# A change to a kernel

A Trainium2 kernel in Tile for eight cores. Each change is traced through the code before it is run; then its result is given, and at the end why.

## The inputs

From the reference program:

~~~python
D_MODEL = 1024
BATCH = 1
SEQ = 256
DEPTH = 4
N_MIXERS = 3
N_A = (DEPTH + 2) // N_MIXERS
N_B = (DEPTH + 1) // N_MIXERS
N_C = DEPTH // N_MIXERS
DA_HEADS = 8
DA_HEAD_DIM = 64
DA_QK = 2 * DA_HEADS * DA_HEAD_DIM
DA_V = DA_HEADS * 2 * DA_HEAD_DIM
HG_EXPAND = 128
HG_HEADS = D_MODEL // HG_EXPAND
HG_KDIM = HG_EXPAND
HG_VDIM = D_MODEL // HG_HEADS
HG_FDIM = HG_HEADS * HG_KDIM
HG_CHUNK = 64
SW_Q_HEADS = 16
SW_KV_HEADS = 2
SW_HEAD_DIM = 64
SW_GROUP = SW_Q_HEADS // SW_KV_HEADS
SW_WINDOW = 128
SW_IN = SW_Q_HEADS * SW_HEAD_DIM + 2 * SW_KV_HEADS * SW_HEAD_DIM
N_BUCKETS = 32
MAX_DISTANCE = 128
N_BIAS_HEADS = 16
BLOCK = 128
D_FF = 4 * D_MODEL
PLE_DIM = 256
ALPHA = (2 * DEPTH) ** 0.25
BETA = (8 * DEPTH) ** -0.25
LN_EPS = 1e-5
RMS_EPS = 1e-6
kernel_name = "hybrid_diffattn_hgrn2_swa_sink_trunk"
_drawn_inputs = setup_float32
def setup_float32(seed: int = 0) -> dict:
    key = jax.random.key(0)
    ks = jax.random.split(key, 24)
    f32 = jnp.float32
    D = D_MODEL
    def nrm(k, shape, scale):
        return jax.random.normal(k, shape, f32) * scale
    return {
        "x": nrm(ks[0], (BATCH, SEQ, D), 1.0),
        "p": nrm(ks[1], (DEPTH, BATCH, SEQ, PLE_DIM), 1.0),
        "rel_bias": nrm(ks[2], (N_BUCKETS, N_BIAS_HEADS), 0.5),
        "hg_lower_bound": nrm(ks[3], (DEPTH, HG_FDIM), 0.1),
        "da_w_in": nrm(ks[4], (N_A, D, 2 * DA_QK + DA_V), D ** -0.5),
        "da_lambda": nrm(ks[5], (N_A, 4, DA_HEAD_DIM), 0.1),
        "da_subln": 1.0 + nrm(ks[6], (N_A, 2 * DA_HEAD_DIM), 0.02),
        "da_w_out": nrm(ks[7], (N_A, DA_V, D), DA_V ** -0.5 * BETA),
        "hg_w_in": nrm(ks[8], (N_B, D, 2 * HG_FDIM + 2 * D), D ** -0.5),
        "hg_gnorm": 1.0 + nrm(ks[9], (N_B, HG_VDIM), 0.02),
        "hg_w_out": nrm(ks[10], (N_B, D, D), D ** -0.5 * BETA),
        "sw_w_in": nrm(ks[11], (N_C, D, SW_IN), D ** -0.5),
        "sw_sinks": nrm(ks[12], (N_C, SW_Q_HEADS), 0.5),
        "sw_w_out": nrm(ks[13], (N_C, SW_Q_HEADS * SW_HEAD_DIM, D), (SW_Q_HEADS * SW_HEAD_DIM) ** -0.5 * BETA),
        "ln_g": 1.0 + nrm(ks[14], (DEPTH, 2, D), 0.02),
        "ln_b": nrm(ks[15], (DEPTH, 2, D), 0.02),
        "w_up": nrm(ks[16], (DEPTH, D, D_FF), D ** -0.5),
        "w_down": nrm(ks[17], (DEPTH, D_FF, D), D_FF ** -0.5 * BETA),
        "w_ple": nrm(ks[18], (DEPTH, PLE_DIM, D), PLE_DIM ** -0.5 * 0.5),
        "w_ple_gate": nrm(ks[19], (DEPTH, D, D), D ** -0.5),
    }
def setup_float32(seed=0):
    import zlib
    import numpy as np
    out = dict(_drawn_inputs(seed))
    spreads = {}
    factors = {'hg_lower_bound': 8.0, 'da_subln': 8.0, 'hg_gnorm': 21.524, 'sw_sinks': 8.0}
    for name, (base, spread) in spreads.items():
        noise = np.random.default_rng([zlib.crc32(name.encode()), seed]).standard_normal(out[name].shape)
        drawn = base * np.exp(spread * noise) if base else spread * noise
        out[name] = jnp.asarray(drawn.astype(out[name].dtype))
    for name, factor in factors.items():
        out[name] = (out[name] * factor).astype(out[name].dtype)
    return out
def setup_inputs():
    return {k: jnp.asarray(v).astype(jnp.bfloat16) for k, v in setup_float32(0).items()}
~~~

## The kernel

This version passes the check below. Parts that the changes do not touch are left out, as marked.

~~~python
import math
import ml_dtypes
import numpy as np
import concourse.bass as bass
from concourse import mybir
BF = mybir.dt.bfloat16
F32 = mybir.dt.float32
AF = mybir.ActivationFunctionType
ALU = mybir.AluOpType
AX = mybir.AxisListType
GROUPS = [list(range(8))]
DEPTH = 4
ALPHA = (2 * DEPTH) ** 0.25
LN_EPS = 1e-5
RMS_EPS = 1e-6
NEG = -1e30
A_HI = float(np.float32(ALPHA).astype(ml_dtypes.bfloat16))
A_LO = ALPHA - A_HI
ALL = ("core_a", "core_b", "hbm")
LEVELS = (1, 2, 4, 8, 16, 32, 64)
def input_shard_spec():
    return {
        "rel_bias": (None, ALL),
        "hg_lower_bound": (None, ALL),
        "da_w_out": (None, ALL, None),
        "hg_w_out": (None, ALL, None),
        "sw_w_out": (None, ALL, None),
        "sw_sinks": (None, ALL),
        "w_up": (None, None, ALL),
        "w_down": (None, ALL, None),
        "w_ple": (None, None, ALL),
        "w_ple_gate": (None, None, ALL),
    }
def _buckets():
    n = np.arange(256)
    nf = np.maximum(n, 1).astype(np.float32)
    large = 16 + (np.log(nf / np.float32(16)) / np.float32(math.log(8.0)) * np.float32(16)).astype(np.int32)
    return np.where(n < 16, n, np.minimum(large, 31))
def _constants():
    bf = ml_dtypes.bfloat16
    eye = np.eye(128, dtype=np.float32)
    onehot = np.zeros((32, 384), np.float32)
    bk = _buckets()
    for x in range(256):
        onehot[bk[255 - x], x] = 1.0
    a = np.concatenate([eye[::-1], eye * A_HI, eye * A_LO], axis=1)
    s = np.arange(128)[:, None]
    masks, spans = [], []
    for m in LEVELS[:6]:
        t = np.array([t for t in range(128) if (t // m) % 2 == 1])[None, :]
        masks.append(((s // m) % 2 == 0) & (s // (2 * m) == t // (2 * m)))
    masks.append(eye > 0)
    j, t = np.arange(128)[:, None], np.arange(128)[None, :]
    for m in LEVELS:
        mid = (t // (2 * m)) * 2 * m + m
        left = (t < mid) & (j > t) & (j < mid)
        right = (t >= mid) & (j >= mid) & (j <= t)
        spans.append(left | right)
    spans += [j > t, j <= t]
    b = np.concatenate(masks + spans, axis=1).astype(np.float32)
    return eye.astype(bf), onehot.astype(bf), a.astype(bf), b.astype(bf)
STREAMS = (
    "000000000010b010b00100b00111100011111bb010001111101110110010000000001111bb0111000111101110010bb000000011111111"
    "0011000100111100000bb00000000111000000000011111111111bb111111111111111bb10000000000111110100101111000111000100"
    "011111111000000000100010001011000bb0011110000000000001100001011111000bb0110011000011100001bb111111111111bb1111"
    "10111111111110000000000111001100111000101111101000000000000000000000000011111111111101111110001111111111110000"
    "bb0bb0bb011100011bbb1111100010111000001111001111100000000000000000011111101111110110110111bb010000000010011111"
    "010001111001111bb10000111111000100bb1000011010000000001bb11000010000000000011011111111111011000111111111111110"
    "10010001111100001111001001110001001111010000000011100000000110001111111111011100110011010111000000000001111000"
    "10111111111100000011101100111000011000010000000010000111101011111111111110000001100001111111111101001000010111"
    "11001000111011110000111001000110111011"
)
WARM = (
    "00005200000000000000000000200000000000000010000000000006000000000000002000600000000000000000000000000050000000"
    "20000000000000000000000001000000000000000000000000000000000000000000000000000000000200000000000000700000000700"
    "00000000000050000000000100000000000000000000000000000000003000000000000000300000000000000000000000000000000010"
    "00030000000000001000000400000000000500000000000000000000001000000000000000000000000010000000000000000000000000"
    "00000000010000000000000004000000000000b00000000000300000000000000000005000000000000000000000000000000000040020"
    "00000000000000000000003000000000000000000000000000000000000000000000000000000000000000000000000000000000000000"
    "00030000000000000000200000000007000000000020000000000000000000000000000000000000000000100040000000000000020200"
    "00000000000000000040000000000001000000000000000000010000000000000000000000000000000000000000000000000000000000"
    "00000000000000006000300000000000000000"
)
class Cols(float):
    def __new__(cls, n, c):
        self = super().__new__(cls, n * max(0.027, c / 2300))
        self.n, self.c = n, c
        return self
def in_order(prog):
    pos = {s: 0 for s in prog}
    order = []
    for c, f in zip(STREAMS, WARM):
        s = "bg" if c == "b" else int(c)
        eng, cost, fn, r, w, lat, bk, unit, rel = prog[s][pos[s]]
        pos[s] += 1
        order.append((fn, bk, int(f, 17), (s, eng, 0.0, float(cost), r, w)))
    assert all(pos[s] == len(prog[s]) for s in prog)
    return order
def kernel(tc, ins, outs):
    nc = tc.nc
    V, S, T, DMA = nc.vector, nc.scalar, nc.tensor, nc.sync
    out = outs[0]
    with (
        tc.sbuf_pool(name="wts", bufs=1) as wp,
        tc.sbuf_pool(name="act", bufs=1) as ap,
        tc.psum_pool(name="ps", bufs=1) as pp,
    ):
        id_np, oh_np, ca_np, cb_np = _constants()
        id_d, oh_d = nc.inline_tensor(id_np, name="const_i"), nc.inline_tensor(oh_np, name="const_o")
        ca_d, cb_d = nc.inline_tensor(ca_np, name="const_a"), nc.inline_tensor(cb_np, name="const_b")
        pid_v = nc.vector.partition_id()
        def bank(b, i, name, dtype=F32):
            return pp.tile([128, 512 if dtype == F32 else 1024], dtype, name=name, tag=f"b{b}p{i}")
        S.preload_act_table_set("natural_log_exp_and_others")
        ident = wp.tile([128, 128], BF, name="ident")
        onehot = wp.tile([32, 384], BF, name="onehot")
        ca = wp.tile([128, 384], BF, name="ca")
        cb = wp.tile([128, 512 + 9 * 128], BF, name="cb")
        x_sb = [ap.tile([128, 1024], BF, name="x_sb", tag=f"ex1{b}") for b in range(2)]
        flip, a_hi, a_lo = ca[:, 0:128], ca[:, 128:256], ca[:, 256:384]
        rb = wp.tile([32, 2], BF, name="rb")
        lnrows = wp.tile([128, 128], BF, name="lnrows")
        misc = wp.tile([7, 128], BF, name="misc")
        lam_in = wp.tile([128, 2, 4, 64], BF, name="lam_in")
        sink = wp.tile([128, 2], BF, name="sink")
        p_sb = [wp.tile([128, 2, 256], BF, name=f"p{l}") for l in range(DEPTH)]
        win, wout, up, down, gate, ple = {}, {}, {}, {}, {}, {}
        ready = {}
        chain = []
        clock = [1.4]
        def load(out, in_, cost, key=None, pace=0):
            d = DMA.dma_start(out=out, in_=in_)
            if pace:
                tc.add_manual_dep(d.ins, chain[-pace].ins.name, mybir.DependencyInfo(mybir.DependencyClass.Sync, mybir.DependencyReason.DATA), reason="paced load")
            chain.append(d)
            clock[0] += max(cost + 0.15, 1.35) if pace == 2 else cost * 1.05
            if key:
                ready[key] = clock[0] + 0.5
        def cols(l, src, a, c0, n, key=None, pace=0):
            load(win[l][:, :, c0 : c0 + n], src.rearrange("(k p) n -> p k n", p=128)[:, :, bass.ds(a[0] + (pid_sp * a[1] if a[2] == 1 else (pid_sp // a[2]) * a[1]), n)], 1.46, key, pace)
        wout_src = {0: ins["da_w_out"][0], 1: ins["hg_w_out"][0], 2: ins["sw_w_out"][0], 3: ins["da_w_out"][1]}
        def load_rest(l, pace):
            load(wout[l][:], wout_src[l], 0.77, f"wo{l}", pace)
            us = ins["w_up"][l].rearrange("(k p) n -> p k n", p=128)
            ds_ = ins["w_down"][l].rearrange("(k p) n -> p k n", p=128)
            for h in range(4):
                load(up[l][:, 2 * h : 2 * h + 2, :], us[:, 2 * h : 2 * h + 2, :], 0.77, f"up{l}", pace)
            for h in range(4):
                load(down[l][:, h : h + 1, :], ds_[:, h : h + 1, :], 0.77, f"down{l}", pace)
            load(gate[l][:], ins["w_ple_gate"][l].rearrange("(k p) n -> p k n", p=128), 1.46, f"gate{l}", pace)
            load(ple[l][:], ins["w_ple"][l].rearrange("(k p) n -> p k n", p=128), 0.37, f"ple{l}", pace)
            load(p_sb[l][:], ins["p"][l, 0].rearrange("(h q) d -> q h d", q=128), 0.42, f"p{l}", pace)
        for l in range(DEPTH):
            win[l] = wp.tile([128, 8, 512 if l == 1 else 384], BF, name=f"win{l}")
            wout[l] = wp.tile([128, 1024], BF, name=f"wout{l}")
            up[l] = wp.tile([128, 8, 512], BF, name=f"up{l}")
            down[l] = wp.tile([128, 4, 1024], BF, name=f"down{l}")
            gate[l] = wp.tile([128, 8, 128], BF, name=f"gate{l}")
            ple[l] = wp.tile([128, 2, 128], BF, name=f"ple{l}")
        for o_, i_ in (
            (rb[:], ins["rel_bias"][:, :]),
            (onehot[:], oh_d[:]),
            (ident[:], id_d[:]),
        ):
            S.dma_start(out=o_, in_=i_)
        load(x_sb[0][:], ins["x"][0, 0:128, :], 0.8, "x0")
        pid_sp = nc.sync.partition_id()
        for a in range(2):
            cols(0, ins["da_w_in"][0], (a * 1024, 128, 1), a * 128, 128, f"w0i{a}")
        load(x_sb[1][:], ins["x"][0, 128:256, :], 0.8, "x1")
        for o_, i_ in (
            (ca[:], ca_d[:]),
            (lnrows[0:64, :], ins["ln_g"].rearrange("l s (c p) -> (l s c) p", p=128)),
            (lnrows[64:128, :], ins["ln_b"].rearrange("l s (c p) -> (l s c) p", p=128)),
            (lam_in[:].rearrange("p a b c -> p (a b c)"), ins["da_lambda"].rearrange("a b c -> (a b c)").partition_broadcast(128)),
        ):
            DMA.dma_start(out=o_, in_=i_)
        scratch = nc.dram_tensor("bias_scratch", [2, 2, 384], BF)
        tsb = wp.tile([2, 2, 384], BF, name="tsb")
        V.memset(tsb[:], NEG)
        bias_da = wp.tile([128, 2, 256], BF, name="bias_da")
        bias_sw = wp.tile([128, 2, 256], BF, name="bias_sw")
        tab = bank(1, 3, "tab")
        junk = wp.tile([128, 256], BF, name="junk")
        V.memset(junk[:], 0.0)
        warm = bank(0, 3, "warm")
        for _ in range(4):
            T.matmul(warm[:, 0:256], junk[:, 0:128], junk[:], start=True, stop=True)
        T.matmul(tab[0:2, 0:384], rb[:], onehot[:], start=True, stop=True)
        for _ in range(3):
            T.matmul(warm[:, 0:256], junk[:, 0:128], junk[:], start=True, stop=True)
        S.copy(tsb[:, 0, 0:256], tab[0:2, 0:256])
        S.copy(tsb[:, 1, 128:256], tab[0:2, 128:256])
        S.dma_start(out=scratch[:, :, :], in_=tsb[:])
        cols(0, ins["da_w_in"][0], (2048, 128, 1), 256, 128, "w0i2")
        for i, t in enumerate((bias_da, bias_sw)):
            base = scratch[0, i, 0:256]
            DMA.dma_start(out=t[:], in_=bass.AP(tensor=base.tensor, offset=base.offset, ap=[[1, 128], [768, 2], [1, 256]]))
        load(misc[0:2, :], ins["da_subln"][:, :], 0.02)
        load(misc[2:3, :], ins["hg_gnorm"][:, :], 0.02)
        load(misc[3:7, :], ins["hg_lower_bound"][:, :], 0.02)
        load(sink[:], ins["sw_sinks"][0].partition_broadcast(128), 0.06)
        ready.update({"x0": 3.5, "w0i0": 5.9, "w0i1": 7.3, "x1": 8.0, "w0i2": 9.6, "bias": 9.6, "biasw": 10.0, "lam": 9.0, "misc": 9.8})
        clock[0] = 9.8
        load_rest(0, 2)
        load(cb[:], cb_d[:], 1.0, "cb", 2)
        for a in (1, 0, 3, 2):
            cols(1, ins["hg_w_in"][0], (a * 1024, 128, 1), a * 128, 128, f"w1i{a}", 2)
        load_rest(1, 2)
        cols(2, ins["sw_w_in"][0], (0, 128, 1), 0, 128, "w2i0", 2)
        cols(2, ins["sw_w_in"][0], (1024, 64, 4), 128, 64, "w2i1", 2)
        cols(2, ins["sw_w_in"][0], (1152, 64, 4), 256, 64, "w2i2", 2)
        load_rest(2, 2)
        for a in range(3):
            cols(3, ins["da_w_in"][1], (a * 1024, 128, 1), a * 128, 128, f"w3i{a}", 2)
        load_rest(3, 2)
        PE, DV, AC, PO = "pe", "dve", "act", "pool"
        prog = {0: [], 1: [], "bg": []}
        R = {}
        def O(st, eng, cost, fn, r=(), w=(), lat=None, bk=None, unit=False, rel=None):
            prog[st].append((eng, cost, fn, tuple(r), tuple(w), 0.18 if lat is None else lat, bk, unit, rel))
        def mmc(n, c):
            return Cols(n, c)
        ones_ln = wp.tile([128, 128], BF, name="ones_ln")
        ones_dv = wp.tile([128, 128], BF, name="ones_dv")
        V.memset(ones_ln[:], 1.0 / 1024)
        V.memset(ones_dv[:], 1.0 / 128)
        eps_rms = wp.tile([128, 1], F32, name="eps_rms")
        V.memset(eps_rms[:], RMS_EPS)
        eps_ln = wp.tile([128, 1], F32, name="eps_ln")
        V.memset(eps_ln[:], LN_EPS)
        one = wp.tile([128, 1], F32, name="one")
        V.memset(one[:], 1.0)
        par = wp.tile([128, 135], F32, name="par")
        parb = wp.tile([128, 128], BF, name="parb")
        def par_t():
            ps = R["par"]
            T.transpose(ps[:, 0:128], lnrows[:], ident[:])
            T.transpose(ps[:, 128:135], misc[:], ident[0:7, 0:7])
        def ln_gb(l, s):
            c = l * 16 + s * 8
            return par[:, c : c + 8], par[:, 64 + c : 64 + c + 8]
        lam_init = {l: 0.8 - 0.6 * math.exp(-0.3 * l) for l in (0, 3)}
        subln = {l: wp.tile([128, 1], F32, name=f"subln{l}") for l in (0, 3)}
        neglam = {l: wp.tile([128, 1], F32, name=f"neglam{l}") for l in (0, 3)}
        lprod = wp.tile([128, 4, 64], F32, name="lprod")
        lsum = wp.tile([128, 4], F32, name="lsum")
        lexp = wp.tile([128, 4], F32, name="lexp")
        lv = lam_in[:].rearrange("p j (a c) d -> p (j a) c d", c=2)
        def lam_a():
            V.tensor_tensor(lprod[:], lv[:, :, 0, :], lv[:, :, 1, :], ALU.mult)
            V.tensor_reduce(lsum[:], lprod[:], AX.X, ALU.add)
        def lam_b():
            for j, l in enumerate((0, 3)):
                V.scalar_tensor_tensor(neglam[l][:], lexp[:, 2 * j + 1 : 2 * j + 2], -lam_init[l], lexp[:, 2 * j : 2 * j + 1], ALU.add, ALU.subtract)
        lbm = wp.tile([128, 1], F32, name="lbm")
        lbe = wp.tile([128, 4], F32, name="lbe")
        lbs = wp.tile([128, 1], F32, name="lbs")
        lbr = wp.tile([128, 1], F32, name="lbr")
        gnh = wp.tile([128, 1], F32, name="gnh")
        fc1 = wp.tile([128, 1], F32, name="fc1")
        fc2 = wp.tile([128, 1], F32, name="fc2")
        nfc2 = wp.tile([128, 1], F32, name="nfc2")
        sinkf = wp.tile([128, 2], F32, name="sinkf")
        negsink = wp.tile([128, 2], F32, name="negsink")
        def par_e():
            ps = R["par"]
            V.tensor_copy(par[:], ps[:, 0:135])
            V.tensor_copy(parb[:], ps[:, 0:128])
            for j, l in enumerate((0, 3)):
                V.tensor_scalar(subln[l][:], par[:, 128 + j : 129 + j], 1.0 - lam_init[l], None, ALU.mult)
        def par_h():
            V.tensor_copy(gnh[:], par[:, 130:131])
            V.tensor_reduce(lbm[:], par[:, 131:135], AX.X, ALU.max, negate=True)
            S.activation(lbe[:], par[:, 131:135], AF.Exp, bias=lbm[:], accum_out=lbs[:])
            V.tensor_copy(sinkf[:], sink[:])
            V.tensor_scalar(negsink[:], sinkf[:], -1.0, None, ALU.mult)
        def par_h2():
            V.reciprocal(lbr[:], lbs[:])
            V.tensor_tensor(fc1[:], lbr[:], lbe[:, 1:2], ALU.mult)
            V.tensor_scalar(fc2[:], fc1[:], -1.0, 1.0, ALU.mult, ALU.add)
            V.tensor_scalar(nfc2[:], fc2[:], -1.0, None, ALU.mult)
        O("bg", DV, 0.7, lam_a, ["lam"], ["lama"])
        O("bg", AC, 0.1, lambda: S.activation(lexp[:], lsum[:], AF.Exp), ["lama"], ["lamb"])
        O("bg", DV, 0.15, lam_b, ["lamb"], ["lambda"])
        O("bg", PE, 0.15, par_t, ["misc"], ["parps"], bk=("par", (1, 1), "parps", BF), unit=True)
        O("bg", DV, 0.6, par_e, ["parps"], ["par"])
        O("bg", DV, 0.6, par_h, ["par"], ["parh"])
        O("bg", DV, 0.6, par_h2, ["parh"], ["parh2"])
        hT = {}
        for b in range(2):
            def x_t(b=b):
                hT[b] = ap.tile([128, 8, 128], BF, name="hT", tag=f"hT{b}")
                for k in range(8):
                    T.transpose(R[b, "xps"][:, k * 128 : (k + 1) * 128], x_sb[b][:, k * 128 : (k + 1) * 128], ident[:])
            def x_e(h, b=b):
                (V.tensor_copy if h == 0 else S.copy)(hT[b][:, 4 * h : 4 * h + 4, :].rearrange("p a b -> p (a b)"), R[b, "xps"][:, 512 * h : 512 * h + 512])
            O(b, PE, 0.6, x_t, ["x%d" % b], ["xps%d" % b], bk=((b, "xps"), (b, 3), "xps", BF))
            O(b, DV, 0.35, lambda x_e=x_e: x_e(0), ["xps%d" % b], ["xa%d" % b])
            O(b, AC, 0.5, lambda x_e=x_e: x_e(1), ["xps%d" % b, "xa%d" % b], [f"hT{b}0", f"hT{b}1"])
        qz = {}
        for b in range(2):
            for m in range(2):
                qz[b, m] = wp.tile([128, 128], BF, name=f"qz{b}{m}")
                nc.gpsimd.memset(qz[b, m][:], 0.0)
        vz = wp.tile([128, 2, 2, 128], BF, name="vz")
        nc.gpsimd.memset(vz[:], 0.0)
        ple5, biasU, biasG = {}, {}, {}
        def background(l):
            pT = ap.tile([128, 2, 256], BF, name=f"pT{l}", tag="pT")
            ple5[l] = wp.tile([128, 256], F32, name=f"ple5_{l}")
            biasU[l] = wp.tile([128, 4], F32, name=f"biasU{l}")
            biasG[l] = wp.tile([128, 1], F32, name=f"biasG{l}")
            def t():
                ps = R["pps"]
                for k in range(2):
                    for h in range(2):
                        T.transpose(ps[:, (k * 2 + h) * 128 : (k * 2 + h + 1) * 128], p_sb[l][:, h, k * 128 : (k + 1) * 128], ident[:])
            def m():
                for k in range(2):
                    T.matmul(R["pleps"][:, 0:256], ple[l][:, k, :], pT[:, k, :], start=k == 0, stop=k == 1)
            def u():
                for c in range(4):
                    for k in range(8):
                        j = 64 + l * 16 + k
                        T.matmul(R["bups"][:, c : c + 1], up[l][:, k, c * 128 : (c + 1) * 128], parb[:, j : j + 1], start=k == 0, stop=k == 7)
            def g():
                for k in range(8):
                    j = 64 + l * 16 + 8 + k
                    T.matmul(R["bgps"][:, 4:5], gate[l][:, k, :], parb[:, j : j + 1], start=k == 0, stop=k == 7)
            O("bg", PE, mmc(32, 1), u, [f"up{l}", "par"], ["bu"], bk=("bups", (1, 1), "bups", F32), unit=True)
            O("bg", DV, 0.1, lambda: V.tensor_copy(biasU[l][:], R["bups"][:, 0:4]), ["bu"], [f"biasU{l}"])
            O("bg", PE, mmc(8, 1), g, [f"gate{l}", "par"], ["bgp"], bk=("bgps", (1, 1), "bgps", F32), unit=True)
            O("bg", DV, 0.1, lambda: V.tensor_scalar(biasG[l][:], R["bgps"][:, 4:5], -1.0, None, ALU.mult), ["bgp"], [f"biasG{l}"])
            O("bg", PE, 0.3, t, [f"p{l}"], ["pps"], bk=("pps", (1, 1), "pps", BF), unit=True)
            O("bg", AC, 0.5, lambda: S.copy(pT[:].rearrange("p a b -> p (a b)"), R["pps"][:, 0:512]), ["pps"], [f"pT{l}"])
            O("bg", PE, mmc(2, 256), m, [f"pT{l}", f"ple{l}"], ["plep"], bk=("pleps", (1, 1), "pleps", F32), unit=True)
            O("bg", AC, 0.3, lambda: S.copy(ple5[l][:], R["pleps"][:, 0:256]), ["plep"], [f"ple5{l}"])
        cc_now = {}
        def send(b, key, names, dst, src, size=0.365, **pattern):
            def fn():
                cc, sem, d = cc_now["cc"], cc_now["sems"].pop(0), dst()
                inc = cc.remote_dma_broadcast_einops(d, src(), remote_sem=sem, **pattern)
                cc.wait_inc(sem, inc, acquire=[d])
            O(b, PO, 0.1, fn, names, [key], lat=str(size))
        def nt(b, name, shape, dt):
            R[b, name] = t = ap.tile(shape, dt, name=name, tag=f"{name}{b}")
            return t
        def evict(b, i, bk):
            def fn():
                h = i // 2
                if i % 2 == 0:
                    nt(b, f"part{h}", [128, 8, 4, 16], BF)
                o = R[b, f"part{h}"][:, :, 2 * (i % 2) : 2 * (i % 2) + 2, :].rearrange("p s f t -> p f s t")
                src = R[b, "pp", i][:, 0:256].rearrange("p (f s t) -> p f s t", f=2, s=8)
                (V.tensor_copy if i % 2 == 0 else S.copy)(o, src)
            O(b, DV if i % 2 == 0 else AC, 0.33 if i % 2 == 0 else 0.27, fn, [f"pp{b}{i}"], [f"part{b}{i}"], rel=(b, bk))
            if i % 2 == 1:
                h = i // 2
                send(b, f"recv{b}{h}", [f"part{b}{i - 1}", f"part{b}{i}"], lambda: dsts[b, "recv", h][:], lambda: R[b, f"part{h}"][:].rearrange("p s f t -> p s (f t)"), rearrange="R p S c -> S p R c")
        def sum_norm(b, l, s):
            gc, bc = ln_gb(l, s)
            gcol = gc.unsqueeze(2).to_broadcast([128, 8, 16])
            bcol = bc.unsqueeze(2).to_broadcast([128, 8, 16])
            def z(h):
                return R[b, "sum", h][:, 0:64].rearrange("p (f t) -> p f t", t=16)
            def total(h):
                ps = R[b, "sum", h]
                own = R[b, "own"][:, 4 * h : 4 * h + 4, :].rearrange("p f t -> p (f t)")
                T.matmul(ps[:, 0:64], a_hi, own, start=True, stop=False)
                T.matmul(ps[:, 0:64], a_lo, own, start=False, stop=False)
                for r in range(8):
                    T.matmul(ps[:, 0:64], ident[:], dsts[b, "recv", h][:, r, :], start=False, stop=r == 7)
            def zcopy(h):
                S.copy(nt(b, f"z1{h}", [128, 4, 16], BF)[:], z(h))
                S.activation(nt(b, f"z2{h}", [128, 4, 16], BF)[:], z(h), AF.Square)
            def stats(h):
                for i in range(2):
                    for f in range(4):
                        T.matmul(R[b, "st"][:, 16 * i : 16 * i + 16], ones_ln[:], R[b, f"z{i + 1}{h}"][:, f, :], start=h + i + f == 0, stop=h + i + f == 5)
            def mean():
                S.activation(nt(b, "m2", [128, 16], F32)[:], R[b, "st"][:, 0:16], AF.Square)
                S.copy(nt(b, "mean", [128, 16], F32)[:], R[b, "st"][:, 0:16])
            def var():
                m2, (t, v) = R[b, "m2"], (nt(b, n_, [128, 16], F32) for n_ in ("vt", "var"))
                V.tensor_tensor(t[:], R[b, "st"][:, 16:32], m2[:], ALU.max)
                V.tensor_tensor(v[:], t[:], m2[:], ALU.subtract)
            def center():
                zc = nt(b, "zc", [128, 8, 16], F32)
                zg = nt(b, "zg", [128, 8, 16], F32)
                for h in range(2):
                    V.tensor_tensor(zc[:, 4 * h : 4 * h + 4, :], z(h), R[b, "mean"][:].unsqueeze(1).to_broadcast([128, 4, 16]), ALU.subtract)
                V.tensor_tensor(zg[:], zc[:], gcol, ALU.mult)
            def rstd():
                ln_, rs = nt(b, "lnv", [128, 16], F32), nt(b, "rs", [128, 16], F32)
                S.activation(ln_[:], R[b, "var"][:], AF.Ln, bias=eps_ln[:])
                S.activation(rs[:], ln_[:], AF.Exp, scale=-0.5)
            def scale(h):
                V.tensor_tensor(nt(b, f"nrm{h}", [128, 4, 16], BF)[:], R[b, "zg"][:, 4 * h : 4 * h + 4, :], R[b, "rs"][:].unsqueeze(1).to_broadcast([128, 4, 16]), ALU.mult)
            def own():
                t = nt(b, "own", [128, 8, 16], BF)
                for h in range(2):
                    V.tensor_tensor(t[:, 4 * h : 4 * h + 4, :], R[b, f"nrm{h}"][:], bcol[:, 4 * h : 4 * h + 4, :], ALU.add)
            for h in range(2):
                O(b, PE, mmc(10, 64), lambda h=h: total(h), [f"recv{b}{h}", f"own{b}"], [f"sum{b}{h}"], bk=((b, "sum", h), (b, 2 + h), "sum", F32))
                O(b, AC, 0.22, lambda h=h: zcopy(h), [f"sum{b}{h}"], [f"z{b}{h}"])
            for h in range(2):
                O(b, PE, mmc(8, 16), lambda h=h: stats(h), [f"z{b}{h}"], [f"st{b}{h}"], **(dict(bk=((b, "st"), (b, 0), "st", F32)) if h == 0 else {}))
            O(b, AC, 0.16, mean, [f"st{b}1"], [f"mean{b}"], lat=0.1)
            O(b, DV, 0.3, var, [f"mean{b}"], [f"var{b}"])
            O(b, AC, 0.45, rstd, [f"var{b}"], [f"rstd{b}"], lat=0.14)
            O(b, DV, 0.6, center, [f"var{b}"], [f"zc{b}"], lat=0.1)
            for h in range(2):
                O(b, DV, 0.13, lambda h=h: scale(h), [f"rstd{b}", f"zc{b}"], [f"nrm{b}{h}"])
                send(b, f"h{s}{b}{h}", [f"nrm{b}{h}"], lambda h=h: dsts[b, "h0", h][:] if s == 0 else dsts[b, "h1"][:, h, :, :], lambda h=h: R[b, f"nrm{h}"][:].rearrange("p f t -> p (f t)"), repeat="R p c -> S p R c")
            if s == 0:
                O(b, DV, 0.26, own, [f"nrm{b}1"], [f"own{b}"])
        kT, vv = {}, {}
        def qkv_mm(b, l, ps, c, i, h=None):
            t = slice(0, 128) if h is None else slice(64 * h, 64 * h + 64)
            for k in range(8):
                T.matmul(ps[:, i * 128 + t.start : i * 128 + t.stop], win[l][:, k, c : c + 128], hT[b][:, k, t], start=k == 0, stop=k == 7)
        def take_own(b):
            def fn():
                R[b, "own"] = ap.tile([128, 8, 16], BF, name="own", tag=f"own{b}")
                V.tensor_copy(R[b, "own"][:], hT[b][:, :, bass.ds(pid_v * 16, 16)])
            O(b, DV, 0.1, fn, [f"hT{b}0", f"hT{b}1"], [f"own{b}"])
        def attention(b, l):
# ... lines 429 to 434 left out
            if b == 0:
                kT[l] = wp.tile([128, 256], BF, name=f"kT{l}")
                vv[l] = vz if sw else wp.tile([128, 2, 128], BF, name=f"vv{l}")
                if sw:
                    O("bg", DV, 0.4, lambda: V.tensor_copy(win[l][:, :, 192:256], win[l][:, :, 128:192]), ["w2i1"], ["w2k"])
            bias = bias_sw if sw else bias_da
            def mm_q(h):
                qkv_mm(b, l, R[b, "q"], 0, 0, h)
            def mm_k(h):
                qkv_mm(b, l, R[b, "k"], 128, 0, h)
            def mm_v():
                for k in range(8):
                    T.matmul(R[b, "v"][:, 0:dv], hT[b][:, k, :], win[l][:, k, 256 : 256 + dv], start=k == 0, stop=k == 7)
            def e_v():
                if sw:
                    S.copy(vz[:, 0, b, 0:64], R[b, "v"][:, 0:64])
                    S.copy(vz[:, 1, b, 64:128], R[b, "v"][:, 0:64])
                else:
                    S.copy(vv[l][:, b, :], R[b, "v"][:, 0:128])
            def e_q(m):
                S.activation(qz[b, m][64 * m : 64 * m + 64, :], R[b, "q"][64 * m : 64 * m + 64, 0:128], AF.Copy, scale=0.125)
            def bias_mm():
                T.matmul(R[b, "sc", 0][:, 0:nk], flip, bias[:, 0, ko:256], start=True, stop=False)
            def score(m):
                if m == 1:
                    R[b, "sc", 1] = bank(b, 0, "sc1")
                    T.matmul(R[b, "sc", 1][:, 0:nk], flip, bias[:, 1, ko:256], start=True, stop=False)
                T.matmul(R[b, "sc", m][:, 0:nk], qz[b, m][:], kT[l][:, 0:nk], start=False, stop=True)
            def mx(m):
                R[b, "mx", m] = t = ap.tile([128, 1], F32, name=f"mx{m}", tag=f"mx{m}{b}")
                V.tensor_reduce(t[:], R[b, "sc", m][:, 0:nk], AX.X, ALU.max, negate=True)
                if sw:
                    R[b, "mx", m] = t2 = ap.tile([128, 1], F32, name=f"mxs{m}", tag=f"mxs{m}{b}")
                    V.tensor_tensor(t2[:], t[:], negsink[:, m : m + 1], ALU.min)
            def ex(m):
                R[b, "e", m] = e = ap.tile([128, 256], BF, name=f"e{m}", tag=f"e{m}{b}")
                R[b, "es", m] = es = ap.tile([128, 1], F32, name=f"es{m}", tag=f"es{m}{b}")
                if sw:
                    R[b, "sk", m] = sk = ap.tile([128, 1], F32, name=f"sk{m}", tag=f"sk{m}{b}")
                    S.activation(sk[:], sinkf[:, m : m + 1], AF.Exp, bias=R[b, "mx", m][:])
                S.activation(e[:, 0:nk], R[b, "sc", m][:, 0:nk], AF.Exp, bias=R[b, "mx", m][:], accum_out=es[:])
            def diag(m):
                R[b, "dg", m] = dg = ap.tile([128, 128], BF, name=f"dg{m}", tag=f"dg{m}{b}")
                r_ = ap.tile([128, 1], F32, name=f"rec{m}", tag=f"rec{m}{b}")
                den = R[b, "es", m]
                if sw:
                    den = ap.tile([128, 1], F32, name=f"den{m}", tag=f"den{m}{b}")
                    V.tensor_tensor(den[:], R[b, "es", m][:], R[b, "sk", m][:], ALU.add)
                V.reciprocal(r_[:], den[:])
                if sw or m == 0:
                    V.tensor_scalar(dg[:], ident[:], r_[:], None, ALU.mult)
                else:
                    V.tensor_scalar(dg[:], ident[:], r_[:], neglam[l][:], ALU.mult, ALU.mult)
            def tr():
                if nb > 2:
                    R[b, "pt", 1] = bank(b, 2, "aT1")
                for kb in range(b + 1):
                    for m in range(2):
                        i = m * (b + 1) + kb if sw else kb
                        T.matmul(R[b, "pt", i // 2][:, (i % 2) * 128 : (i % 2) * 128 + 128], R[b, "e", m][:, kb * 128 : (kb + 1) * 128], R[b, "dg", m][:], start=sw or m == 0, stop=sw or m == 1)
            def e_t(h):
                if h == 0:
                    R[b, "aT", 0] = ap.tile([128, 2, 128], BF, name="aT", tag=f"aT{b}")
                    n = min(2, nb)
                else:
                    R[b, "aT", 1] = ap.tile([128, 2, 128], BF, name="aT1", tag=f"aT1{b}")
                    n = nb - 2
                (S.copy if h == 0 else V.tensor_copy)(R[b, "aT", h][:, 0:n, :].rearrange("p a b -> p (a b)"), R[b, "pt", h][:, 0 : n * 128])
            def av():
                ops = R[b, "o"]
                for m in range(nm):
                    for kb in range(b + 1):
                        i = m * (b + 1) + kb
                        lhs = vz[:, m, kb, :] if sw else vv[l][:, kb, :]
                        T.matmul(ops[:, 0:128], lhs, R[b, "aT", i // 2][:, i % 2, :], start=i == 0, stop=i == nb - 1)
# ... lines 510 to 530 left out
            if sw:
                def e_o():
                    R[b, "oT"] = ap.tile([128, 128], BF, name="oT", tag=f"oT{b}")
                    S.copy(R[b, "oT"][:], R[b, "o"][:, 0:128])
                O(b, AC, 0.16, e_o, [f"o{b}"], [f"oT{b}"])
            else:
                rms(b, 1)
                def e_o():
                    R[b, "oT"] = ap.tile([128, 128], BF, name="oT", tag=f"oT{b}")
                    V.scalar_tensor_tensor(R[b, "oT"][:], R[b, "o"][:, 0:128], subln[l][:], R[b, "rstd"][:], ALU.mult, ALU.mult)
                O(b, DV, 0.25, e_o, [f"rms{b}", "par"], [f"oT{b}"])
        def rms(b, bk):
            def sq():
                R[b, "sq"] = ap.tile([128, 128], BF, name="sq", tag=f"sq{b}")
                S.activation(R[b, "sq"][:], R[b, "o"][:, 0:128], AF.Square)
            def ms():
                T.matmul(R[b, "ms"][:, 0:128], ones_dv[:], R[b, "sq"][:], start=True, stop=True)
            def rs():
                R[b, "rstd"] = r = ap.tile([128, 128], F32, name="rstd", tag=f"rstd{b}")
                S.activation(r[:], R[b, "ms"][:, 0:128], AF.Ln, bias=eps_rms[:])
                S.activation(r[:], r[:], AF.Exp, scale=-0.5)
# ... lines 552 to 555 left out
        def hgrn(b, l):
            def nt_(name, shape, dt):
                return nt(b, name, shape, dt)
            def mm_f(h):
                qkv_mm(b, l, R[b, "f"], 128, 0, h)
            def mm_qg():
                qkv_mm(b, l, R[b, "qg"], 0, 0)
                qkv_mm(b, l, R[b, "qg"], 384, 1)
            def mm_v():
                for k in range(8):
                    T.matmul(R[b, "v"][:, 0:128], hT[b][:, k, :], win[l][:, k, 256:384], start=k == 0, stop=k == 7)
            def e_v():
                hgv[b] = wp.tile([128, 128], BF, name=f"hgv{b}")
                V.tensor_copy(hgv[b][:], R[b, "v"][:, 0:128])
            def sigmoid(src, name, n):
                u = nt_(name, [128, n], F32)
                S.activation(u[:], src, AF.Exp, scale=-1.0)
                S.activation(u[:], u[:], AF.Ln, bias=one[:])
                S.activation(u[:], u[:], AF.Exp, scale=-1.0)
                return u
            def decay():
                s_ = sigmoid(R[b, "f"][:, 0:128], "sf", 128)
                S.activation(nt_("lgf", [128, 128], BF)[:], s_[:], AF.Ln, bias=fc1[:], scale=fc2[:])
            def kin():
                V.tensor_scalar(nt_("kin", [128, 128], F32)[:], R[b, "sf"][:], nfc2[:], fc2[:], ALU.mult, ALU.add)
                V.tensor_copy(nt_("kb", [128, 128], BF)[:], R[b, "kin"][:])
            def tr():
                T.transpose(R[b, "lT"][:, 0:128], R[b, "lgf"][:], ident[:])
            def e_tr():
                V.tensor_copy(nt_("lgT", [128, 128], BF)[:], R[b, "lT"][:, 0:128])
            def span_mm(h):
                if h == 0:
                    T.matmul(R[b, "E", 0][:, 0:512], R[b, "lgT"][:], cb[:, 512:1024], start=True, stop=True)
                else:
                    T.matmul(R[b, "E", 1][:, 0:384], R[b, "lgT"][:], cb[:, 1024:1408], start=True, stop=True)
                    T.matmul(R[b, "E", 1][:, 384:512], R[b, "lgT"][:], cb[:, 1408 + b * 128 : 1536 + b * 128], start=True, stop=True)
            def span_ex(h):
                R[b, f"ex{h}"] = t = ap.tile([128, 4, 128], F32, name=f"ex{h}", tag=f"ex1{b}" if h else f"hT{b}")
                S.activation(t[:].rearrange("p a b -> p (a b)"), R[b, "E", h][:, 0:512], AF.Exp)
            def qg_sig():
                R[b, "sg"] = sigmoid(R[b, "qg"][:, 0:256], "sq", 256)
            def silu():
                V.tensor_tensor(nt_("q2", [128, 128], F32)[:], R[b, "sg"][:, 0:128], R[b, "qg"][:, 0:128], ALU.mult)
                V.tensor_tensor(nt_("sg2", [128, 128], F32)[:], R[b, "sg"][:, 128:256], R[b, "qg"][:, 128:256], ALU.mult)
                V.tensor_copy(nt_("qb", [128, 128], BF)[:], R[b, "q2"][:])
            def split(t, m):
                return t.rearrange("p (n c t) -> p n c t", c=2, t=m)
            def level(i, m, side):
                if i == 0 and side == 0:
                    for j in range(7):
                        nt_(f"W{j}", [128, 128], BF)
                e = split(R[b, f"ex{i // 4}"][:, i % 4, :], m)
                w = split(R[b, f"W{i}"][:], m)
                a = split(R[b, "kin" if side == 0 else "q2"][:], m)
                V.tensor_tensor(w[:, :, side, :], e[:, :, side, :], a[:, :, side, :], ALU.mult)
            def a_mm(i, m):
                w = R[b, f"W{i}"]
                if i == 0:
                    T.matmul(R[b, "aps"][:, 384:512], R[b, "kb"][:], R[b, "qb"][:], start=True, stop=True)
                o = R[b, "aps"][:, i * 64 : (i + 1) * 64] if i < 6 else R[b, "bps"][:, 0:64]
                T.matmul(o.rearrange("p (n t) -> p n t", t=m), w[:], split(w[:], m)[:, :, 1, :], start=True, stop=True)
            def mask(h):
                t = nt_(f"am{h}", [128, 256], BF)
                V.tensor_tensor(t[:], R[b, "aps"][:, h * 256 : h * 256 + 256], cb[:, h * 256 : h * 256 + 256], ALU.mult)
            def full():
                if b == 0:
                    khalf[0] = wp.tile([128, 128], BF, name="khalf")
                    V.tensor_tensor(khalf[0][:], R[b, "kin"][:], R[b, "ex1"][:, 3, :], ALU.mult)
                else:
                    V.tensor_tensor(nt_("qfull", [128, 128], BF)[:], R[b, "q2"][:], R[b, "ex1"][:, 3, :], ALU.mult)
            def cross():
                T.matmul(R[b, "bps"][:, 64:192], khalf[0][:], R[b, "qfull"][:], start=True, stop=True)
            def e_b():
                n = 64 if b == 0 else 192
                S.copy(nt_("bm", [128, 192], BF)[:, 0:n], R[b, "bps"][:, 0:n])
            def av():
                ops = R[b, "o"]
                bm = R[b, "bm"]
                T.matmul(ops[:, 0:128], hgv[b][:], R[b, "am1"][:, 128:256], start=True, stop=False)
                for i, m in enumerate(LEVELS[:6]):
                    a = R[b, f"am{i // 4}"][:, (i % 4) * 64 : (i % 4) * 64 + 64]
                    T.matmul(split(ops[:, 0:128], m)[:, :, 1, :], hgv[b][:], a.rearrange("p (n t) -> p n t", t=m), start=False, stop=False)
                if b == 1:
                    T.matmul(ops[:, 0:128], hgv[0][:], bm[:, 64:192], start=False, stop=False)
                T.matmul(ops[:, 64:128], hgv[b][0:64, :], bm[0:64, 0:64], start=False, stop=True)
            def e_o1():
                V.scalar_tensor_tensor(nt_("on", [128, 128], F32)[:], R[b, "o"][:, 0:128], gnh[:], R[b, "sg2"][:], ALU.mult, ALU.mult)
            def e_o2():
                V.tensor_tensor(nt_("oT", [128, 128], BF)[:], R[b, "on"][:], R[b, "rstd"][:], ALU.mult)
# ... lines 645 to 652 left out
            O(b, DV, 0.52, kin, [f"lgf{b}"], [f"kin{b}"])
            O(b, PE, mmc(1, 512), lambda: span_mm(0), [f"lgT{b}", "cb"], [f"E0{b}"], bk=((b, "E", 0), (b, 2), "E0", F32))
            O(b, PE, mmc(1, 512), lambda: span_mm(1), [f"lgT{b}", "cb"], [f"E1{b}"], bk=((b, "E", 1), (b, 0), "E1", F32))
            O(b, AC, 0.5, lambda: span_ex(0), [f"E0{b}"], [f"ex0{b}"])
            O(b, DV, 0.2, e_v, [f"v{b}"], [f"hgv{b}"])
# ... lines 658 to 663 left out
                    def lv_(i=i, m=m):
                        level(i, m, 0)
                        level(i, m, 1)
# ... lines 667 to 683 left out
        def mixer(b, l):
            take_own(b)
            (hgrn if l == 1 else attention)(b, l)
            banks = (3, 1, 0, 2)
            for i in range(4):
                def fn(i=i):
                    for f in (2 * i, 2 * i + 1):
                        T.matmul(R[b, "pp", i][:, (f % 2) * 128 : (f % 2) * 128 + 128], wout[l][:, f * 128 : (f + 1) * 128], R[b, "oT"][:], start=True, stop=True)
                O(b, PE, mmc(2, 128), fn, [f"oT{b}", f"wo{l}"], [f"pp{b}{i}"], bk=((b, "pp", i), (b, banks[i]), "pp", F32))
            for i in range(4):
                evict(b, i, banks[i])
            sum_norm(b, l, 0)
        def ffn(b, l):
            for h in range(2):
                for c in range(4):
                    def upm(c=c, h=h):
                        ps = R[b, "up", c]
                        x = dsts[b, "h0", h][:].rearrange("p r (f t) -> p r f t", t=16)
                        for k in range(4):
                            T.matmul(ps[:, 0:128], up[l][:, 4 * h + k, c * 128 : (c + 1) * 128], x[:, :, k, :], start=h + k == 0, stop=h + k == 4)
                    kw = dict(bk=((b, "up", c), (b, c), "up", F32)) if h == 0 else {}
                    O(b, PE, mmc(4, 128), upm, [f"h0{b}{h}", f"up{l}", f"biasU{l}"], [f"up{b}{c}{h}"], **kw)
            steps, squares = [], []
            for c in range(4):
                def relu(c=c):
                    rl, ps = nt(b, f"rl{c}", [128, 128], F32), R[b, "up", c][:, 0:128]
                    if c % 2 == 0:
                        S.activation(rl[:], ps, AF.Relu, bias=biasU[l][:, c : c + 1])
                    else:
                        V.tensor_scalar(rl[:], ps, biasU[l][:, c : c + 1], 0.0, ALU.add, ALU.max)
                def sqr(c=c):
                    hid, rl = nt(b, f"hid{c}", [128, 128], BF), R[b, f"rl{c}"]
                    if c % 2 == 0:
                        V.tensor_tensor(hid[:], rl[:], rl[:], ALU.mult)
                    else:
                        S.activation(hid[:], rl[:], AF.Square)
                steps.append(((DV if c % 2 else AC, 0.26 if c % 2 else 0.25, relu, [f"up{b}{c}1", f"biasU{l}"], [f"rl{b}{c}"]), dict(rel=(b, c))))
                squares.append(((AC if c % 2 else DV, 0.2, sqr, [f"rl{b}{c}"], [f"hid{b}{c}"]), {}))
            for a, kw in (steps[0], steps[1], squares[0], steps[2], steps[3], squares[1], squares[2], squares[3]):
                O(b, *a, **kw)
            def dn(i, ks):
                for f in (2 * i, 2 * i + 1):
                    for k in ks:
                        T.matmul(
                            R[b, "pp", i][:, (f % 2) * 128 : (f % 2) * 128 + 128],
                            down[l][:, k, f * 128 : (f + 1) * 128],
                            R[b, f"hid{k}"][:],
                            start=k == 0 and f == 2 * i,
                            stop=k == 3 and f == 2 * i + 1,
                        )
            for i in range(4):
                O(b, PE, mmc(4, 128), lambda i=i: dn(i, (0, 1)), [f"hid{b}0", f"hid{b}1", f"rl{b}{i}", f"down{l}"], [f"pph{b}{i}"], bk=((b, "pp", i), (b, i), "pp", F32))
            for i in range(4):
                O(b, PE, mmc(4, 128), lambda i=i: dn(i, (2, 3)), [f"hid{b}2", f"hid{b}3", f"pph{b}{i}"], [f"pp{b}{i}"])
# ... lines 738 to 742 left out
            def mm(h):
                x = dsts[b, "h1"][:, h, :, :].rearrange("p r (f t) -> p r f t", t=16)
                for k in range(4):
                    T.matmul(R[b, "gps"][:, 0:128], gate[l][:, 4 * h + k, :], x[:, :, k, :], start=h + k == 0, stop=h + k == 4)
            def slb():
                bc = par[:, bass.ds(pid_v + (64 + l * 16 + 8), 1)].unsqueeze(2).to_broadcast([128, 8, 16])
                x = dsts[b, "h1"][:, bass.ds(pid_v // 4, 1), :, bass.ds((pid_v % 4) * 16, 16)].rearrange("p h r t -> p (h r) t")
                V.tensor_tensor(nt(b, "sl", [128, 128], F32)[:].rearrange("p (r t) -> p r t", t=16), x, bc, ALU.add)
            def ex():
                u = [nt(b, f"gs{h}", [128, 64], F32) for h in range(2)]
                for h in range(2):
                    S.activation(u[h][:], R[b, "gps"][:, 64 * h : 64 * h + 64], AF.Exp, scale=-1.0, bias=biasG[l][:])
                for h in range(2):
                    S.activation(u[h][:], u[h][:], AF.Ln, bias=one[:])
                for h in range(2):
                    S.activation(u[h][:], u[h][:], AF.Exp, scale=-1.0)
            def gp():
                for h in range(2):
                    V.tensor_tensor(nt(b, f"gp{h}", [128, 64], F32)[:], ple5[l][:, b * 128 + 64 * h : b * 128 + 64 * h + 64], R[b, f"gs{h}"][:], ALU.mult)
            def sg(h):
                if last:
                    if h == 0:
                        nt(b, "hol", [128, 128], BF)
                    o = R[b, "hol"][:, 64 * h : 64 * h + 64]
                else:
                    o = nt(b, f"ho{h}", [128, 64], BF)[:]
                V.tensor_tensor(o, R[b, f"gp{h}"][:], R[b, "sl"][:, 64 * h : 64 * h + 64], ALU.add)
# ... lines 770 to 779 left out
                def trn():
                    T.transpose(R[b, "hop"][:, 0:128], R[b, "hol"][:], ident[:])
                def cp():
                    V.tensor_copy(nt(b, "ho2", [128, 128], BF)[:], R[b, "hop"][:, 0:128])
# ... lines 784 to 786 left out
                def done():
                    DMA.dma_start(out=out[0, b * 128 : (b + 1) * 128, :], in_=dsts[b, "hx"][:].rearrange("p r c -> p (r c)"))
                O(b, "none", 0.0, done, [f"hx{b}1"], [f"end{b}"], lat=0)
            else:
                def done(h):
                    hT[b] = dsts[b, "hx"]
# ... lines 793 to 802 left out
        for b in range(2):
            for h in range(2):
                dsts[b, "recv", h] = ap.tile([128, 8, 64], BF, name=f"recv{b}{h}")
                dsts[b, "h0", h] = ap.tile([128, 8, 64], BF, name=f"h0{b}{h}")
            dsts[b, "h1"] = ap.tile([128, 2, 8, 64], BF, name=f"h1{b}")
            dsts[b, "hx"] = ap.tile([128, 8, 128], BF, name=f"hx{b}")
        E = mybir.EngineType
# ... lines 810 to 821 left out
~~~

## The check

Each version is built for the chip and then run in the instruction-level simulator with its race detector on. The run must end, and the outputs must be finite and agree with the reference within bounds. A version can fail by a data race, a semaphore race, a deadlock, NaN or inf, wrong values, a read of memory that it has not written, or a refusal by the build. The simulator fills memory that was never written with NaN and refuses most reads of bytes that still belong to an earlier tile. Tile gives a tile its slot at its first write; tiles of one tag take their slots in the order in which the code first writes them, while other ready work may be reordered; a deadlock over slots is found when the kernel is built. The race detector takes semaphore waits and drains, with what follows from them, as order. Queue order serves between TensorE's matmuls and transposes, except in the row-tile case below; on another engine it does not order a compute instruction's write after an earlier compute instruction's read, whatever the distance. It also counts as data races, when nothing orders them, two engines on one PSUM bank and 32-partition quadrant, reads included; two matmuls from different row tiles of one tiling mode into one bank and quadrant; and two Pool instructions in which different Q7 cores both read or both write the same 16 partitions, the cores being counted from each operand's start partition. A wait on an engine's compute instruction covers its earlier compute instructions. Most reads of SBUF or PSUM bytes last written under another tensor's name are refused, padding included.

## Change 1, to the kernel above

~~~diff
--- before.py
+++ after.py
@@ -202,18 +202,18 @@
         load(sink[:], ins["sw_sinks"][0].partition_broadcast(128), 0.06)
         ready.update({"x0": 3.5, "w0i0": 5.9, "w0i1": 7.3, "x1": 8.0, "w0i2": 9.6, "bias": 9.6, "biasw": 10.0, "lam": 9.0, "misc": 9.8})
         clock[0] = 9.8
-        load_rest(0, 2)
-        load(cb[:], cb_d[:], 1.0, "cb", 2)
-        for a in (1, 0, 3, 2):
-            cols(1, ins["hg_w_in"][0], (a * 1024, 128, 1), a * 128, 128, f"w1i{a}", 2)
-        load_rest(1, 2)
-        cols(2, ins["sw_w_in"][0], (0, 128, 1), 0, 128, "w2i0", 2)
-        cols(2, ins["sw_w_in"][0], (1024, 64, 4), 128, 64, "w2i1", 2)
-        cols(2, ins["sw_w_in"][0], (1152, 64, 4), 256, 64, "w2i2", 2)
-        load_rest(2, 2)
+        load_rest(0, 3)
+        load(cb[:], cb_d[:], 1.0, "cb", 3)
+        for a in (1, 0, 3, 3):
+            cols(1, ins["hg_w_in"][0], (a * 1024, 128, 1), a * 128, 128, f"w1i{a}", 3)
+        load_rest(1, 3)
+        cols(2, ins["sw_w_in"][0], (0, 128, 1), 0, 128, "w2i0", 3)
+        cols(2, ins["sw_w_in"][0], (1024, 64, 4), 128, 64, "w2i1", 3)
+        cols(2, ins["sw_w_in"][0], (1152, 64, 4), 256, 64, "w2i2", 3)
+        load_rest(2, 3)
         for a in range(3):
-            cols(3, ins["da_w_in"][1], (a * 1024, 128, 1), a * 128, 128, f"w3i{a}", 2)
-        load_rest(3, 2)
+            cols(3, ins["da_w_in"][1], (a * 1024, 128, 1), a * 128, 128, f"w3i{a}", 3)
+        load_rest(3, 3)
         PE, DV, AC, PO = "pe", "dve", "act", "pool"
         prog = {0: [], 1: [], "bg": []}
         R = {}
~~~

### Trace

1. The diff has one hunk, in the load section.
 - `load_rest(0, 2)` and the other three `load_rest` calls become pace 3. This touches the paced dependency index `chain[-pace]` and the `pace == 2` branch of `clock`.
 - The `cb` load goes to pace 3.
 - The `cols(1, ...)` loop goes to pace 3, and its tuple changes from `(1, 0, 3, 2)` to `(1, 0, 3, 3)`. This touches `win[1]` column ranges and the keys `w1i{a}`.
 - The `cols(2, ...)` and `cols(3, ...)` calls go to pace 3. No tags, shapes or PSUM banks change.

2. Pace first. `load` runs `tc.add_manual_dep(d.ins, chain[-pace].ins.name, ...)` before `chain.append(d)`. Question: does `chain[-3]` exist at the first paced load? The earlier `load` calls append x0, w0i0, w0i1, x1, w0i2, misc three times and sink. Constants loaded through `DMA.dma_start` directly do not append. That gives nine entries before `load_rest(0, 3)`. At its first load, `wout[0]`, `chain[-3]` is the second misc load (`misc[2:3, :]`), where pace 2 took `misc[3:7, :]`. The index exists.

3. Direction of the edge. With pace 2 load n depends on load n-2; with pace 3, on load n-3. Both point to an earlier instruction on the same issuing queue, so no cycle can arise from the change. One more load may be in flight at once. The Trainium skill's DMA page says two in-flight DMAs that share a semaphore let a wait pass early, but these semaphores are Tile's to generate, with a wait per instruction tick. Each paced load writes its own `wp` tile or a disjoint column range of one, so two in flight do not overlap, except where step 5 finds otherwise. No pacing edge is what carries data to a consumer: `T.matmul` on `win`, `wout`, `up` and `down` gets its order from Tile's access tracking.

4. The clock. `clock[0] += max(cost + 0.15, 1.35) if pace == 2 else cost * 1.05` takes the other branch at pace 3. `ready` values become smaller. Does `ready` decide the emission order? `in_order(prog)` walks `STREAMS` and `WARM` and takes entries by `pos[s]`; it reads neither `clock` nor `ready`. The string therefore fixes the order. Whether the left-out tail of the kernel uses `ready` is not visible, but a change to times there could at most reorder estimates, and the printed `in_order` ignores them. A missing key in `ready` is taken up in step 9.

5. The tuple. `cols(1, ins["hg_w_in"][0], (a * 1024, 128, 1), a * 128, 128, f"w1i{a}", 3)` is run by hand.
 - First trip, a=1: destination `win[1][:, :, 128:256]`, source columns from 1024 + pid*128, key `w1i1`.
 - Second, a=0: destination columns 0:128, source from pid*128, key `w1i0`.
 - Third, a=3: destination 384:512, source from 3072 + pid*128, key `w1i3`.
 - Fourth, a=3 again: the same destination 384:512, same source, same key.

 With a=2 gone, nothing in this loop writes `win[1][:, :, 256:384]`. The tile is `[128, 8, 512]` for `l == 1`, so columns 256 to 383 lie inside it.

6. Does anything else write those columns? The printed writers of `win[l]` are `cols` and the `V.tensor_copy(win[l][:, :, 192:256], win[l][:, :, 128:192])` under `if sw`, which is for layer 2 (its key is `w2i1`). `cols(0, ...)`, `cols(2, ...)` and `cols(3, ...)` go to other tiles. `win[1]` has its own name in pool `wts` with `bufs=1`, so its slot is not shared with a tile that left data there. Nothing initialises the tile by memset. The columns are never written.

7. Who reads them? In `hgrn`, `mm_v` runs `T.matmul(R[b, "v"][:, 0:128], hT[b][:, k, :], win[l][:, k, 256:384], start=k == 0, stop=k == 7)` for k from 0 to 7, with l=1. The first trip reads `win[1][:, 0, 256:384]`, a middle trip `win[1][:, 4, 256:384]`, the last `win[1][:, 7, 256:384]`; all are unwritten. `mm_f` reads from 128 and `mm_qg` from 0 and from 384, all loaded. `e_v` copies the result into `hgv[b]`, which feeds `av`. The `O` call for `mm_v` is left out, but `e_v` is printed with `[f"v{b}"]` as its need, so v is produced. `STREAMS` is consumed completely, by the assert `pos[s] == len(prog[s])`.

8. What form does the failure take? The simulator fills never-written memory with NaN. The moving operand of `mm_v` would be NaN, so `R[b, "v"]` would be NaN. The check lists both a read of memory not written and NaN. "Refuses a read of bytes that still belong to an earlier tile" does not apply, because no earlier tile held these bytes under another name: `wts` has one slot per name and the pool opens at the start. Is there a refusal of a plain unwritten read? The statement says only that such memory is filled with NaN. Tile's tracking knows that `win[1]` as a tile was written in part, so a build complaint about a tile with no writer does not arise on that ground.

9. Could the key go missing before that? `ready` loses `w1i2`. Operations presumably name `w1i2` among their needs in left-out lines. `in_order` discards nothing about needs; it puts `r` into the tuple, and the consumer of it is left out. The printed code shows `ready` written only by `load` and `update`, and the emission order from strings. A lookup failing is not decided by printed lines. Nothing in the passing path shows a lookup.

10. The double write. The two loads to 384:512 are two DMAs writing the same bytes. The Trainium skill's DMA page says DMAs on one queue are not ordered in completion. Tile tracks the write-after-write on `win[1]` and makes the second wait for the first, as it generates all semaphores; the values are also equal. No race there.

11. The propagation of NaN. `hgv[b]` in NaN enters `T.matmul(ops[:, 0:128], hgv[b][:], ...)`; the sum is NaN, then `rms` squares it, `e_o1` and `e_o2` carry it to `oT`, the projection and `evict` send it to every core, and `sum_norm` spreads it. All later layers and the output become NaN. `ALU.max` in `var` does not mask it: it takes m2, which comes from NaN sums also.

12. Weighing. The pace change is harmless: earlier targets exist, edges point backward, and consumers have their own waits. The tuple change is certain on every schedule: `win[1][:, :, 256:384]` is never loaded and `mm_v` multiplies it. Between G and E, the root event is a matmul reading bytes that nobody wrote; the simulator's stated reaction to memory never written is NaN, while it explicitly refuses only bytes of an earlier tile. The first event in the chain is the read itself, which the check names as a failure of its own, "a read of memory that it has not written", and it comes before any NaN result in PSUM. The forecast is a failure by the uninitialised read of the layer-1 value weights, with NaN in the output as the second likeliest report.

Verdict before the run: it reads memory that it has not written, or goes out of bounds (chance of passing: 2 in 100).

### Result

The version read memory that it had not written, or went out of bounds.

~~~text
concourse.bass_interp.WorkerFailure: Worker process crashed during simulation: 1 (exit code 1), 2 (exit code 1), 3 (exit code 1), 4 (exit code 1), 5 (exit code 1), 6 (exit code 1), 8 (exit code 1)
Worker 1 raised RuntimeError: Attempt to read data for sbuf tensor win1_127 (id: 27) accessed memory that's uninitialized
(The other workers' errors are in this exception's `raised`, and on stderr.)
~~~

## Trying a fix

Steps 5 to 7 of the trace found this fault: the tuple `(1, 0, 3, 3)` never loads a=2. The message's `win1_127` is the tile `win[1]`, whose columns 256:384 stay uninitialized when the layer-1 `mm_v` reads them. The worker and id numbers add nothing.

~~~diff
--- before.py
+++ after.py
@@ -205,5 +205,5 @@
         load_rest(0, 3)
         load(cb[:], cb_d[:], 1.0, "cb", 3)
-        for a in (1, 0, 3, 3):
+        for a in (1, 0, 3, 2):
             cols(1, ins["hg_w_in"][0], (a * 1024, 128, 1), a * 128, 128, f"w1i{a}", 3)
         load_rest(1, 3)
~~~

With a=2 back, the four loads of `win[1]` cover columns 0:512 once each, so `mm_v` reads loaded weights. Pace 3 stays everywhere. What remains at risk is the looser pacing: `chain[-3]` exists at the first paced load, each load still writes its own bytes, and consumers wait on the tiles they read. The left-out tail may use `ready`, but `in_order` takes its order from `STREAMS`, so a second fault is unlikely. Chance of passing: 93 in 100.

The patched version passed the check.

The pass confirms the cause: with index 2 back in the tuple, the third block is loaded and pace 3 stands on every load the change touched. The patched version was not run on a chip. The patch cures the fault and adds no order; it gives up only the repeated index of the change. That `in_order` makes a second fault from a smaller `ready` unlikely rested partly on left-out lines, though the run showed none.

## Why change 1 failed

The deciding rule is the check's own: a version can fail by a read of memory that it has not written, as `mm_v`'s matmul read of `win[1]` does here. Before the change, the index 2 in `(1, 0, 3, 2)` protected these lines: the four trips covered the four blocks of `win[1]` once each.

A chip would be harmed too (not run): from the code, the value weights of layer 1 are never loaded there either, so `mm_v` would multiply whatever SBUF held and the values would be wrong.

The trace in hindsight. The forecast was right, and steps 5 to 7 decided it. Step 8 is false where it says "The statement says only that such memory is filled with NaN": the check also lists "a read of memory that it has not written" as a failure, as the step itself had noted. The run raised an error at the read, so the NaN spread of step 11 was never reached. Step 12 repeats that the simulator refuses only bytes of an earlier tile, which the run contradicts, but it put the read first, which the result settles. Step 9 left the missing key `w1i2` open; the build got as far as simulation, so no missing key stopped it. The harmless pace of steps 2 to 4 is supported by the patched version, which passed with pace 3 on every load the change touched.

To carry over. When an edit touches a tuple of block indices that drives loads, list the destination column ranges it yields and compare them with every range the consumers read: where the tuple named each block once and its length is unchanged, a repeated index means that this loop no longer loads another block, which is a fault if that block is read and nothing else writes it first.
